# A change to a kernel

A Trainium2 kernel in Tile. Each change is traced through the code before it is run; then its result is given, and at the end why.

## The inputs

From the reference program:

~~~python
D_MODEL = 1024
BATCH = 1
SEQ = 512
DEPTH = 2
HGRN_HEADS = 4
HGRN_DK = D_MODEL // (2 * HGRN_HEADS)
HGRN_DV = D_MODEL // (2 * HGRN_HEADS)
RET_HEADS = 4
RET_DK = D_MODEL // (2 * RET_HEADS)
RET_DV = D_MODEL // (2 * RET_HEADS)
LIN_CHUNK = 64
EVEN_COLS = [HGRN_HEADS * HGRN_DK, HGRN_HEADS * HGRN_DK, HGRN_HEADS * HGRN_DV, HGRN_HEADS * HGRN_DV,
             RET_HEADS * RET_DK, RET_HEADS * RET_DK, RET_HEADS * RET_DV, RET_HEADS * RET_DV]
EVEN_MIX_OUT = HGRN_HEADS * HGRN_DV + RET_HEADS * RET_DV
NSA_HD = 64
NSA_HEADS = D_MODEL // NSA_HD
NSA_KV_GROUPS = 2
CMP_BLOCK = 32
CMP_STRIDE = 16
SLC_BLOCK = 64
SLC_TOPN = 16
WINDOW = 512
Q_BLOCK = 128
KVW = NSA_KV_GROUPS * NSA_HD
ODD_COLS = [NSA_HEADS * NSA_HD, KVW, KVW, KVW, KVW, KVW, KVW, 3 * NSA_HEADS]
FFN_HIDDEN = ((8 * D_MODEL // 3 + 255) // 256) * 256
N_EVEN = (DEPTH + 1) // 2
N_ODD = DEPTH // 2
RMS_EPS = 1e-6
NEG_INF = -1e30
FORCE_SCORE = 1e9
kernel_name = "hgrn2_retention_nsa_hybrid"
def setup_inputs(seed: int = 0) -> dict:
    key = jax.random.key(seed)
    ks = jax.random.split(key, 20)
    f32 = jnp.float32
    w = lambda k, shape, fan_in: jax.random.normal(k, shape, f32) * (fan_in ** -0.5)
    gain = lambda k, shape: 1.0 + 0.02 * jax.random.normal(k, shape, f32)
    even_in = sum(EVEN_COLS)
    odd_in = sum(ODD_COLS)
    return {
        'x': jax.random.normal(ks[0], (BATCH, SEQ, D_MODEL), f32),
        'mix_norm': gain(ks[1], (DEPTH, D_MODEL)),
        'ffn_norm': gain(ks[2], (DEPTH, D_MODEL)),
        'final_norm': gain(ks[3], (D_MODEL,)),
        'even_w_in': w(ks[4], (N_EVEN, D_MODEL, even_in), D_MODEL),
        'hgrn_lower_bounds': 0.1 * jax.random.normal(ks[5], (N_EVEN + 1, HGRN_HEADS * HGRN_DK), f32),
        'hgrn_out_norm': gain(ks[6], (N_EVEN, HGRN_DV)),
        'ret_out_norm': gain(ks[7], (N_EVEN, RET_DV)),
        'even_w_out': w(ks[8], (N_EVEN, EVEN_MIX_OUT, D_MODEL), EVEN_MIX_OUT),
        'odd_w_in': w(ks[9], (N_ODD, D_MODEL, odd_in), D_MODEL),
        'cmp_pos_k': 0.1 * jax.random.normal(ks[10], (N_ODD, CMP_BLOCK, NSA_HD), f32),
        'cmp_pos_v': 0.1 * jax.random.normal(ks[11], (N_ODD, CMP_BLOCK, NSA_HD), f32),
        'cmp_w1_k': w(ks[12], (N_ODD, CMP_BLOCK * NSA_HD, NSA_HD), CMP_BLOCK * NSA_HD),
        'cmp_w2_k': w(ks[13], (N_ODD, NSA_HD, NSA_HD), NSA_HD),
        'cmp_w1_v': w(ks[14], (N_ODD, CMP_BLOCK * NSA_HD, NSA_HD), CMP_BLOCK * NSA_HD),
        'cmp_w2_v': w(ks[15], (N_ODD, NSA_HD, NSA_HD), NSA_HD),
        'odd_w_out': w(ks[16], (N_ODD, NSA_HEADS * NSA_HD, D_MODEL), NSA_HEADS * NSA_HD),
        'ffn_w_gate_up': w(ks[17], (DEPTH, D_MODEL, 2 * FFN_HIDDEN), D_MODEL),
        'ffn_w_down': w(ks[18], (DEPTH, FFN_HIDDEN, D_MODEL), FFN_HIDDEN),
    }
def setup_inputs(seed=0):
    import zlib
    import numpy as np
    out = dict(_drawn_inputs(seed))
    spreads = {}
    factors = {'ffn_norm': 2.953,
     'final_norm': 9.016,
     'hgrn_lower_bounds': 8.0,
     'hgrn_out_norm': 6.027,
     'ret_out_norm': 6.029,
     'cmp_pos_k': 64.0,
     'cmp_pos_v': 8.0,
     'cmp_w1_k': 7.149,
     'cmp_w2_k': 7.677}
    for name, (base, spread) in spreads.items():
        noise = np.random.default_rng([zlib.crc32(name.encode()), seed]).standard_normal(out[name].shape)
        drawn = base * np.exp(spread * noise) if base else spread * noise
        out[name] = __import__('jax').numpy.asarray(drawn.astype(out[name].dtype))
    for name, factor in factors.items():
        out[name] = (out[name] * factor).astype(out[name].dtype)
    return out
~~~

## The kernel

This version passes the check below.

~~~python
import math
from collections import deque
import numpy as np
import concourse.bacc as bacc
import concourse.bass as bass
import concourse.tile as tile
from concourse import mybir
from concourse.bass_utils import run_bass_kernel_spmd
F32 = mybir.dt.float32
F32R = mybir.dt.float32r
U8 = mybir.dt.uint8
AF = mybir.ActivationFunctionType
ALU = mybir.AluOpType
AX = mybir.AxisListType
PSUM = bass.MemoryType.PSUM
P = 128
T = 512
D = 1024
KD = D // P
FH = 2816
NF = FH // P
GROUPS = (8, 7, 7)
WN = 1024
WS = 512
WB = 8
NT = T // P
EPS = 1e-6
NEG = -1e30
NHEAD = 16
XB = 8
QB = 10
PB = 3
SB = 3
RB = 3
LEVELS = (16, 8, 4, 2, 1)
C_GAIN = 0
C_LB = 40
C_HN = 48
C_RN = 49
C_POS = 50
C_VALID = 82
C_N = 83
class Core:
    def __init__(self, tc, io, dbg=None):
        self.tc, self.nc, self.io, self.dbg = tc, tc.nc, io, dbg
    def weight(self, ap, pool=False):
        nc = self.nc
        n = ap.shape[1]
        raw = self.wp.tile([P, WN], F32, tag="raw", name="raw", bufs=RB)
        nc.sync.dma_start(raw[:, :n], ap)
        out = []
        for o in range(0, n, WS):
            m = min(WS, n - o)
            wh = self.wp.tile([P, WS], F32R, tag="wh", name="wh", bufs=WB)
            wl = self.wp.tile([P, WS], F32R, tag="wl", name="wl", bufs=WB)
            nc.scalar.copy(wh[:, :m], raw[:, o:o + m])
            (nc.gpsimd if pool else nc.vector).tensor_tensor(wl[:, :m], raw[:, o:o + m], wh.bitcast(F32)[:, :m],
                                                             ALU.subtract)
            out.append((wh, wl))
        return out
    def mm3(self, ps, ah, al, bh, bl, start, stop):
        mm = self.nc.tensor.matmul
        mm(ps, ah, bh, start=start, stop=False)
        mm(ps, ah, bl, start=False, stop=False)
        return mm(ps, al, bh, start=False, stop=stop)
    def dense_t(self, ps, w, xs):
        n = len(xs)
        for k, (xh, xl) in enumerate(xs):
            wh, wl = w[k * P // WS]
            c = slice(k * P % WS, k * P % WS + P)
            self.mm3(ps, wh[:, c], wl[:, c], xh, xl, k == 0, k == n - 1)
    def norm_tile(self, k, h, gain, acc):
        nc = self.nc
        g = self.par[:, C_GAIN + 8 * gain + k:C_GAIN + 8 * gain + k + 1]
        xh = self.sp.tile([P, T], F32R, tag="xh", name="xh", bufs=XB)
        xl = self.sp.tile([P, T], F32R, tag="xl", name="xl", bufs=XB)
        nc.scalar.activation(xh, h, AF.Identity, scale=g)
        nc.vector.scalar_tensor_tensor(xl, h, g, xh.bitcast(F32), ALU.mult, ALU.subtract)
        self.square(k, h, acc)
        return xh, xl
    def square(self, k, h, acc):
        nc = self.nc
        if k == 0:
            nc.scalar.activation(acc, h, AF.Square)
        else:
            sq = self.sp.tile([P, T], F32, tag="tmp", name="sq", bufs=2)
            nc.scalar.activation(sq, h, AF.Square)
            nc.vector.tensor_tensor(acc, acc, sq, ALU.add)
    def rstd(self, ps, n, out):
        nc = self.nc
        t = self.sp.tile([P, T], F32, tag="tmp", name="rt", bufs=2)
        nc.scalar.activation(t, ps, AF.Ln, bias=self.eps, scale=1.0 / n)
        nc.scalar.activation(out, t, AF.Exp, scale=-0.5)
        nc.vector.scalar_tensor_tensor(t, out, -0.5 / n, out, ALU.mult, ALU.mult)
        nc.vector.scalar_tensor_tensor(t, ps, n * EPS, t, ALU.add, ALU.mult)
        nc.vector.scalar_tensor_tensor(out, t, 1.5, out, ALU.add, ALU.mult)
    def row_rstd(self, acc, psp):
        nc = self.nc
        ps = psp.tile([P, T], F32, tag="mm", name="ps_n")
        nc.tensor.matmul(ps, self.ones, acc, start=True, stop=True)
        r = self.sp.tile([P, T], F32, tag="rstd", name="rstd", bufs=1)
        self.rstd(ps, D, r)
        return r
    def token_rstd(self, r, psp):
        nc = self.nc
        ps = psp.tile([P, T], F32, tag="mm", name="ps_rt")
        for t in range(NT):
            nc.tensor.transpose(ps[:, t * P:(t + 1) * P], r[:, t * P:(t + 1) * P], self.ident)
        rt = self.sp.tile([P, NT], F32, tag="rtok", name="rtok", bufs=2)
        nc.vector.tensor_copy(rt, ps.rearrange("p (t c) -> p t c", c=P)[:, :, 0])
        return rt
    def sigmoid(self, out, z, e):
        nc = self.nc
        nc.vector.tensor_scalar(e, z, -44.0, None, ALU.max)
        nc.scalar.activation(e, e, AF.Exp, scale=-1.0)
        nc.scalar.activation(e, e, AF.Ln, bias=1.0)
        nc.vector.scalar_tensor_tensor(e, z, -1.0, e, ALU.mult, ALU.max)
        nc.scalar.activation(out, e, AF.Exp, scale=-1.0)
    def run(self):
        tc, nc, io = self.tc, self.nc, self.io
        with tc.tile_pool(name="sp", bufs=1) as sp, tc.tile_pool(name="wp", bufs=1) as wp, \
                tc.tile_pool(name="ps", bufs=2, space=PSUM) as psp:
            self.sp, self.wp, self.psp = sp, wp, psp
            self.par = sp.tile([P, C_N], F32, name="par")
            self.ident = sp.tile([P, P], F32, name="ident")
            self.ones = sp.tile([P, P], F32, name="ones")
            self.eps = sp.tile([P, 1], F32, name="eps")
            nc.scalar.preload_act_table_set("natural_log_exp_and_others")
            nc.vector.memset(self.ones, 1.0)
            nc.vector.memset(self.eps, EPS)
            nc.scalar.dma_start(self.par, io["par"])
            h = []
            for k in range(KD):
                t = sp.tile([P, T], F32, tag="h", name="h", bufs=KD)
                (nc.scalar if k % 2 else nc.sync).dma_start(t, io["x"][k])
                h.append(t)
            nc.scalar.dma_start(self.ident, io["ident"])
            self.h = h
            acc = sp.tile([P, T], F32, tag="acc", name="acc", bufs=1)
            xs = [self.norm_tile(k, h[k], 0, acc) for k in range(KD)]
            xs, acc = self.even(xs, acc)
            xs, acc = self.ffn(xs, acc, 0, 2)
            xs, acc = self.odd(xs, acc)
            self.ffn(xs, acc, 1, None)
    def residual(self, m, ps, gain, acc):
        nc = self.nc
        nc.vector.tensor_tensor(self.h[m], ps, self.h[m], ALU.add)
        if gain is None:
            self.square(m, self.h[m], acc)
            return None
        return self.norm_tile(m, self.h[m], gain, acc)
    def ffn(self, xs, acc, layer, next_gain):
        tc, nc, io, sp = self.tc, self.nc, self.io, self.sp
        with tc.tile_pool(name="fs", bufs=1) as fs, tc.tile_pool(name="fps", bufs=6, space=PSUM) as fps:
            r = None
            for half, size in enumerate(GROUPS):
                hid = []
                last = half == len(GROUPS) - 1
                for i in range(size):
                    j = sum(GROUPS[:half]) + i
                    pg = fps.tile([P, T], F32, tag="gu", name="pg")
                    self.dense_t(pg, self.weight(io["gu"][layer, 2 * j]), xs)
                    pu = fps.tile([P, T], F32, tag="gu", name="pu")
                    self.dense_t(pu, self.weight(io["gu"][layer, 2 * j + 1]), xs)
                    if r is None:
                        r = self.row_rstd(acc, self.psp)
                    g = fs.tile([P, T], F32, tag="g", name="g", bufs=2)
                    s = fs.tile([P, T], F32, tag="s", name="s", bufs=2)
                    hh = fs.tile([P, T], F32R, tag="hh", name="hh", bufs=11)
                    hl = fs.tile([P, T], F32R, tag="hl", name="hl", bufs=11)
                    nc.vector.tensor_tensor(g, pg, r, ALU.mult)
                    nc.scalar.activation(s, g, AF.Silu)
                    nc.vector.tensor_tensor(g, pu, r, ALU.mult)
                    nc.vector.tensor_tensor(g, s, g, ALU.mult)
                    nc.scalar.copy(hh, g)
                    nc.vector.tensor_tensor(hl, g, hh.bitcast(F32), ALU.subtract)
                    hid.append((hh, hl))
                out = []
                if last:
                    tc.keep_in_program_order(nc.scalar.preload_act_table_set("natural_log_exp_and_others"))
                    acc = sp.tile([P, T], F32, tag="acc", name="acc", bufs=1)
                for m in range(KD):
                    ps = self.psp.tile([P, T], F32, tag="mm", name="ps_d")
                    self.dense_t(ps, self.weight(io["dn"][layer, m, :, P * (j + 1 - size):P * (j + 1)]), hid)
                    if last:
                        out.append(self.residual(m, ps, next_gain, acc))
                    else:
                        nc.vector.tensor_tensor(self.h[m], ps, self.h[m], ALU.add)
            if next_gain is None:
                r = self.row_rstd(acc, self.psp)
                for m in range(KD):
                    o = fs.tile([P, T], F32, tag="g" if m % 2 else "s", name="o", bufs=2)
                    g = self.par[:, C_GAIN + 32 + m:C_GAIN + 33 + m]
                    nc.vector.scalar_tensor_tensor(o, self.h[m], g, r, ALU.mult, ALU.mult)
                    nc.sync.dma_start(io["out"][m], o)
            return out, acc
    def even(self, xs, acc):
        tc, nc, io, sp, psp = self.tc, self.nc, self.io, self.sp, self.psp
        with tc.tile_pool(name="es", bufs=1) as es, tc.tile_pool(name="eps", bufs=2, space=PSUM) as ep:
            self.es, self.ep = es, ep
            masks = es.tile([P, len(LEVELS) + 1, P], U8, name="masks")
            scan = es.tile([P, T], F32, name="scan")
            nc.scalar.dma_start(scan, io["scan"])
            for i in range(2):
                m = self.etile("dec", 2)
                nc.scalar.dma_start(m[:, :3 * P], io["masks"][:, 3 * P * i:3 * P * (i + 1)])
                nc.vector.tensor_copy(masks[:, 3 * i:3 * i + 3], m[:, :3 * P].rearrange("p (l c) -> p l c", c=P))
            self.masks, self.scan = masks, scan
            lb = es.tile([P, 4], F32, name="lb")
            oml = es.tile([P, 4], F32, name="oml")
            noml = es.tile([P, 4], F32, name="noml")
            b0 = self.par[:, C_LB:C_LB + 4]
            b1 = self.par[:, C_LB + 4:C_LB + 8]
            nc.vector.tensor_tensor(lb, b0, b1, ALU.max)
            nc.vector.tensor_tensor(oml, b1, lb, ALU.subtract)
            nc.vector.tensor_tensor(lb, b0, lb, ALU.subtract)
            nc.scalar.activation(oml, oml, AF.Exp)
            nc.scalar.activation(lb, lb, AF.Exp)
            nc.vector.tensor_tensor(oml, oml, lb, ALU.add)
            nc.vector.reciprocal(oml, oml)
            nc.vector.tensor_tensor(lb, lb, oml, ALU.mult)
            nc.vector.tensor_scalar(oml, lb, -1.0, 1.0, ALU.mult, ALU.add)
            nc.vector.tensor_scalar(noml, oml, -1.0, None, ALU.mult)
            self.lb, self.oml, self.noml = lb, oml, noml
            st = {}
            wq = {"h": deque(), "r": deque()}
            def advance(which, n):
                work = wq[which]
                while n and work:
                    try:
                        next(work[0])
                        n -= 1
                    except StopIteration:
                        work.popleft()
            def proj(col):
                ps = psp.tile([P, T], F32, tag="mm", name="ps_e")
                self.dense_t(ps, self.weight(io["ein"][col]), xs)
                return ps
            ps = proj(4)
            r = self.row_rstd(acc, psp)
            rt = self.token_rstd(r, psp)
            self.r = r
            def values(src, name):
                v = es.tile([P, NT, T], F32, name=name)
                pss = [psp.tile([P, T], F32, tag="mm", name="ps_v") if t < 2 else
                       ep.tile([P, T], F32, tag="lv", name="ps_v") for t in range(NT)]
                for c in range(4):
                    w = self.weight(src[c])
                    for t in range(NT):
                        tok = slice(t * P, (t + 1) * P)
                        for i in range(2):
                            k = 2 * c + i
                            xh, xl = xs[k]
                            self.mm3(pss[t], xh[:, tok], xl[:, tok], *w[i], k == 0, k == 7)
                for t in range(NT):
                    nc.scalar.activation(v[:, t], pss[t], AF.Identity, scale=rt[:, t:t + 1])
                return v
            def rqk(name, col):
                t = es.tile([P, T], F32, tag=name, name=name, bufs=2)
                nc.vector.tensor_tensor(t, proj(col), r, ALU.mult)
                return t
            self.hgrn_f(0, ps, st)
            for item in ("q0", "V", "f1", "q1", "g0", "f2", "q2", "g1", "f3", "q3", "W", "k0", "g2", "r0", "g4", "g3", "k1",
                         "r1", "g5", "k2", "r2", "g6", "k3", "r3", "g7"):
                op, i = item[0], int(item[1:] or 0)
                if op == "f":
                    self.hgrn_f(i, proj(4 + i), st)
                elif op == "q":
                    self.hgrn_q(i, proj(i), st)
                    if i:
                        wq["h"].append(self.hgrn(i, st))
                elif op == "V":
                    st["hv"] = values(io["ehv"], "hv")
                    wq["h"].append(self.hgrn(0, st))
                elif op == "W":
                    st["rv"] = values(io["erv"], "rv")
                elif op == "g":
                    self.gate(i, proj(12 + i if i < 4 else 24 + i), st)
                elif op == "k":
                    st["rk", i] = rqk("rk", 20 + i)
                elif op == "r":
                    st["rq", i] = rqk("rq", 16 + i)
                    wq["r"].append(self.retention(i, st))
                advance("h", 8 if op in "VW" else 4)
                advance("r", 2)
            advance("h", 1000)
            advance("r", 1000)
            outs = []
            for i in range(8):
                oh = sp.tile([P, T], F32R, tag="xh", name="oh", bufs=XB)
                ol = sp.tile([P, T], F32R, tag="xl", name="ol", bufs=XB)
                nc.scalar.copy(oh, st["gate", i])
                nc.vector.tensor_tensor(ol, st["gate", i], oh.bitcast(F32), ALU.subtract)
                outs.append((oh, ol))
            acc2 = sp.tile([P, T], F32, tag="acc", name="acc", bufs=1)
            res = []
            for m in range(KD):
                ps = psp.tile([P, T], F32, tag="mm", name="ps_eo")
                self.dense_t(ps, self.weight(io["eout"][m]), outs)
                res.append(self.residual(m, ps, 1, acc2))
            return res, acc2
    def etile(self, tag, bufs, dt=F32):
        return self.es.tile([P, T], dt, tag=tag, name=tag, bufs=bufs)
    def hgrn_f(self, hd, ps, st):
        nc = self.nc
        col = slice(hd, hd + 1)
        z = self.etile("z", 2)
        e = self.etile("e", 2)
        k = self.etile("hk", 3)
        c = self.etile("hc", 3)
        nc.vector.tensor_tensor(z, ps, self.r, ALU.mult)
        self.sigmoid(z, z, e)
        nc.scalar.activation(e, z, AF.Ln, bias=self.lb[:, col], scale=self.oml[:, col])
        nc.vector.tensor_scalar(k, z, self.noml[:, col], self.oml[:, col], ALU.mult, ALU.add)
        nc.vector.tensor_tensor_scan(c, self.scan, e, 0.0, ALU.mult, ALU.add)
        st["k", hd], st["c", hd] = k, c
    def hgrn_q(self, hd, ps, st):
        nc = self.nc
        z = self.etile("z", 2)
        e = self.etile("e", 2)
        q = self.etile("hq", 3)
        nc.vector.tensor_tensor(q, ps, self.r, ALU.mult)
        self.sigmoid(z, q, e)
        nc.vector.tensor_tensor(q, q, z, ALU.mult)
        st["q", hd] = q
    def gate(self, idx, ps, st):
        nc = self.nc
        z = self.etile("z", 2)
        e = self.etile("e", 2)
        g = self.etile("gate", 8)
        nc.vector.tensor_tensor(g, ps, self.r, ALU.mult)
        self.sigmoid(z, g, e)
        nc.vector.tensor_tensor(g, g, z, ALU.mult)
        st["gate", idx] = g
    def hgrn(self, hd, st):
        nc, es, ep = self.nc, self.es, self.ep
        mm = nc.tensor.matmul
        q, k, c = st["q", hd], st["k", hd], st["c", hd]
        at = [es.tile([P, T - P * b], F32, tag=f"at{b}", name="at", bufs=2) for b in range(NT)]
        for b in range(NT):
            nc.gpsimd.memset(at[b][:, :P], 0.0)
        yield
        def level(s):
            z = self.etile("zz", 2)
            e = self.etile("ee", 2)
            v4 = lambda a: a.rearrange("p (n two s) -> p n two s", two=2, s=s)
            c4, e4, z4 = v4(c), v4(e), v4(z)
            n = T // (2 * s)
            mid = c4[:, :, 0, s - 1:s].broadcast_to([P, n, s])
            nc.vector.tensor_tensor(e4[:, :, 0], mid, c4[:, :, 0], ALU.subtract)
            nc.vector.tensor_tensor(e4[:, :, 1], c4[:, :, 1], mid, ALU.subtract)
            nc.scalar.activation(e, e, AF.Exp)
            nc.vector.tensor_tensor(z4[:, :, 0], e4[:, :, 0], v4(k)[:, :, 0], ALU.mult)
            nc.vector.tensor_tensor(z4[:, :, 1], e4[:, :, 1], v4(q)[:, :, 1], ALU.mult)
            return z
        for s in (64, 32):
            z = level(s)
            yield
            ps = ep.tile([P, T], F32, tag="lv", name="ps_l")
            for b in range(NT):
                for u in range(0, P, 2 * s):
                    o = b * P + u
                    mm(ps[u:u + s, b * P + u + s:b * P + u + 2 * s], z[:, o:o + s], z[:, o + s:o + 2 * s],
                       start=True, stop=True)
            for b in range(NT):
                for u in range(0, P, 2 * s):
                    nc.vector.tensor_copy(at[b][u:u + s, u + s:u + 2 * s],
                                          ps[u:u + s, b * P + u + s:b * P + u + 2 * s])
            yield
        for i, s in enumerate(LEVELS + (0,)):
            if s:
                z = level(s)
                yield
            ps = ep.tile([P, T], F32, tag="lv", name="ps_l")
            for b in range(NT):
                o = slice(b * P, (b + 1) * P)
                if s:
                    mm(ps[:, o], z[:, o], z[:, o], start=True, stop=True)
                else:
                    mm(ps[:, o], k[:, o], q[:, o], start=True, stop=True)
            for b in range(NT):
                nc.vector.copy_predicated(at[b][:, :P], self.masks[:, i], ps[:, b * P:(b + 1) * P])
            yield
        c3 = c.rearrange("p (t s) -> p t s", s=P)
        e = self.etile("ee", 2)
        kr = self.etile("zz", 2)
        qp = self.etile("qp", 1)
        g = es.tile([P, NT], F32, tag="g", name="g", bufs=2)
        last = c3[:, :, P - 1:P].broadcast_to([P, NT, P])
        nc.vector.tensor_tensor(e.rearrange("p (t s) -> p t s", s=P), last, c3, ALU.subtract)
        nc.scalar.activation(e, e, AF.Exp)
        nc.vector.tensor_tensor(kr, e, k, ALU.mult)
        nc.scalar.activation(qp, c, AF.Exp)
        nc.vector.tensor_tensor(qp, qp, q, ALU.mult)
        nc.scalar.activation(g, c3[:, :, P - 1], AF.Exp)
        q2 = self.etile("qp2", 1)
        t2, t3 = slice(2 * P, 3 * P), slice(3 * P, 4 * P)
        nc.vector.tensor_scalar(q2[:, t2], qp[:, t2], g[:, 1:2], None, ALU.mult)
        nc.vector.tensor_scalar(q2[:, :P], qp[:, t3], g[:, 2:3], None, ALU.mult)
        nc.vector.tensor_scalar(q2[:, t3], q2[:, :P], g[:, 1:2], None, ALU.mult)
        yield
        for b in range(NT - 1):
            ps = ep.tile([P, T], F32, tag="lv", name="ps_i")
            kk = kr[:, b * P:(b + 1) * P]
            if b == 0:
                mm(ps[:, :P], kk, qp[:, P:2 * P], start=True, stop=True)
                mm(ps[:, P:3 * P], kk, q2[:, 2 * P:], start=True, stop=True)
            elif b == 1:
                mm(ps[:, :P], kk, qp[:, t2], start=True, stop=True)
                mm(ps[:, P:2 * P], kk, q2[:, :P], start=True, stop=True)
            else:
                mm(ps[:, :P], kk, qp[:, t3], start=True, stop=True)
            nc.scalar.copy(at[b][:, P:], ps[:, :T - P * (b + 1)])
        yield
        yield from self.head_out(hd, at, st["hv"], hd, C_HN, st)
    def retention(self, hd, st):
        nc, es, ep = self.nc, self.es, self.ep
        q, k = st["rq", hd], st["rk", hd]
        at = []
        dec = self.etile("dec", 2)
        nc.sync.dma_start(dec, self.io["dec"][hd])
        for b in range(NT):
            n = T - P * b
            ps = ep.tile([P, T], F32, tag="lv", name="ps_r")
            nc.tensor.matmul(ps[:, :n], k[:, b * P:(b + 1) * P], q[:, b * P:], start=True, stop=True)
            a = es.tile([P, n], F32, tag=f"at{b}", name="at", bufs=2)
            nc.vector.tensor_tensor(a, ps[:, :n], dec[:, :n], ALU.mult)
            at.append(a)
            yield
        yield from self.head_out(4 + hd, at, st["rv"], hd, C_RN, st)
    def head_out(self, idx, at, v, hd, gain, st):
        nc, es, ep = self.nc, self.es, self.ep
        po = ep.tile([P, T], F32, tag="po", name="po")
        for b in range(NT):
            nc.tensor.matmul(po[:, b * P:], v[:, b, hd * P:(hd + 1) * P], at[b], start=b == 0, stop=b == NT - 1)
        sq = self.etile("e", 2)
        nc.scalar.activation(sq, po, AF.Square)
        pn = ep.tile([P, T], F32, tag="pn", name="pn")
        nc.tensor.matmul(pn, self.ones, sq, start=True, stop=True)
        rr = self.etile("rr", 1)
        self.rstd(pn, P, rr)
        o = self.etile("ot", 1)
        nc.vector.tensor_tensor(o, po, rr, ALU.mult)
        z = st["gate", idx]
        nc.vector.scalar_tensor_tensor(z, o, self.par[:, gain:gain + 1], z, ALU.mult, ALU.mult)
        yield
    def odd(self, xs, acc):
        tc, nc, io, sp, psp = self.tc, self.nc, self.io, self.sp, self.psp
        with tc.tile_pool(name="os", bufs=1) as os_, tc.tile_pool(name="ops", bufs=2, space=PSUM) as op:
            self.os, self.op = os_, op
            vt = {}
            for br in "sw":
                for p in "hl":
                    t = os_.tile([P, NT, 192], F32R, name=f"v{br}{p}")
                    nc.gpsimd.memset(t.bitcast(F32)[:, :, 64:128], 0.0)
                    vt[br, p] = t
            kc = os_.tile([P, 64], F32, name="kc")
            nc.gpsimd.memset(kc, 0.0)
            vc = {p: os_.tile([P, P], F32R, name=f"vc{p}") for p in "hl"}
            for p in "hl":
                nc.gpsimd.memset(vc[p].bitcast(F32), 0.0)
            kk = [tuple(os_.tile([P, 2, T], F32R, name=f"k{p}{g}") for p in "hl") for g in range(2)]
            v3 = os_.tile([P, 2, 192], F32, name="v3")
            nc.gpsimd.memset(v3[:, :, 64:128], 0.0)
            gates = os_.tile([P, NT, 48], F32, name="gates")
            g3 = gates.rearrange("p t (h b) -> p t h b", b=3)
            def proj(col):
                ps = psp.tile([P, T], F32, tag="mm", name="ps_o") if col > 2 else \
                    op.tile([P, T], F32, tag="S", name="ps_o", bufs=3)
                self.dense_t(ps, self.weight(io["oin"][col], col > 5), xs)
                return ps
            with tc.tile_pool(name="oe", bufs=1) as oe:
                self.oe = oe
                w1 = [oe.tile([P, 8, P], F32, tag="w1", name="w1", bufs=2) for _ in range(2)]
                w2 = oe.tile([64, 2, 64], F32, name="w2")
                for i in range(2):
                    nc.scalar.dma_start(w1[i], io["w1"][i])
                nc.scalar.dma_start(w2, io["w2"])
                r = rt = None
                for col, name in ((0, "ck"), (1, "cv"), (2, "s"), (3, "w")):
                    ps = proj(col)
                    if r is None:
                        r = self.row_rstd(acc, psp)
                        rt = self.token_rstd(r, psp)
                    z = oe.tile([P, T], F32, tag="z", name="z", bufs=3)
                    nc.vector.tensor_tensor(z, ps, r, ALU.mult)
                    if name[0] == "c":
                        self.compress(name == "cv", z, w1[col], w2, kc, vc)
                    else:
                        for g in range(2):
                            self.keys(z, g, *[a[:, int(name == "w")] for a in kk[g]])
                pss = [psp.tile([P, T], F32, tag="mm", name="ps_v") if t < 2 else
                       op.tile([P, T], F32, tag="S", name="ps_v", bufs=3) for t in range(NT)]
                for k in range(KD):
                    (wh, wl), = self.weight(io["otok"][k])
                    xh, xl = xs[k]
                    for t in range(NT):
                        tok = slice(t * P, (t + 1) * P)
                        self.mm3(pss[t][:, :304], xh[:, tok], xl[:, tok], wh[:, :304], wl[:, :304], k == 0, k == 7)
                vv = lambda a: a.rearrange("p (g d) -> p g d", d=64)
                for t in range(NT):
                    v = oe.tile([P, 304], F32, tag="vz", name="vz", bufs=2)
                    nc.scalar.activation(v, pss[t][:, :304], AF.Identity, scale=rt[:, t:t + 1])
                    for i, br in enumerate("sw"):
                        src = vv(v[:, i * P:(i + 1) * P])
                        vh, vl = vt[br, "h"][:, t], vt[br, "l"][:, t]
                        nc.scalar.copy(vv(vh)[:, 0::2], src)
                        nc.vector.tensor_tensor(vv(vl)[:, 0::2], src, vv(vh.bitcast(F32))[:, 0::2], ALU.subtract)
                        if t == NT - 1:
                            nc.vector.tensor_copy(vv(v3[:, i])[:, 0::2], src)
                    nc.vector.tensor_copy(gates[:, t], v[:, 256:304])
                ge = oe.tile([P, NT, 48], F32, name="ge")
                self.sigmoid(gates, gates, ge)
                nc.vector.tensor_scalar(g3[:, 0, :, 0], g3[:, 0, :, 0], self.par[:, C_VALID:C_VALID + 1], None, ALU.mult)
            with tc.tile_pool(name="ol", bufs=1) as ol_:
                self.ol = ol_
                qz = []
                def query_tile(pr):
                    ps = proj(4 + pr)
                    z = ol_.tile([P, T], F32, tag="qz", name="qz", bufs=QB)
                    nc.vector.scalar_tensor_tensor(z, ps, 0.125, r, ALU.mult, ALU.mult)
                    qz.append(z)
                for pr in range(2):
                    query_tile(pr)
                outs = []
                later = deque()
                def values(pr, g, probs, st):
                    if g == 0:
                        st["po"] = op.tile([P, T], F32, tag="po", name="po", bufs=1)
                        c = slice(64 * (pr % 2), 64 * (pr % 2) + 64)
                        pch, pcl = st["cmp"]
                        self.mm3(st["po"], vc["h"][c], vc["l"][c], pch[c], pcl[c], True, False)
                    po = st["po"]
                    yield from self.head_values(probs, vt, v3, 64 * g, po, g == 1)
                    if g == 1:
                        o = ol_.tile([P, T], F32, tag="qz", name="o", bufs=QB)
                        nc.scalar.copy(o, po)
                        outs.append(o)
                st = {}
                for pr in range(8):
                    if pr % 2 == 0:
                        st = {"cmp": self.cmp_probs(pr // 2, qz, kc, gates)}
                    for g in range(2):
                        hd = g * 8 + pr
                        q = self.query(qz[pr], g)
                        bias = ol_.tile([P, T], F32, tag="bias", name="bias", bufs=2)
                        nc.sync.dma_start(bias, io["bias"][hd])
                        probs = {}
                        prev = values(*later.popleft()) if later else iter(())
                        for _ in self.head_probs(q, kk[g], bias, g3[:, :, hd, 1:3], probs):
                            next(prev, None)
                            next(prev, None)
                        for _ in prev:
                            pass
                        later.append((pr, g, probs, st))
                        if g == 0 and pr + 2 < 8:
                            query_tile(pr + 2)
                for _ in values(*later.popleft()):
                    pass
                for i, o in enumerate(outs):
                    oh = sp.tile([P, T], F32R, tag="xh", name="oh", bufs=XB)
                    ol = sp.tile([P, T], F32R, tag="xl", name="ol", bufs=XB)
                    nc.scalar.copy(oh, o)
                    nc.vector.tensor_tensor(ol, o, oh.bitcast(F32), ALU.subtract)
                    outs[i] = (oh, ol)
            acc2 = sp.tile([P, T], F32, tag="acc", name="acc", bufs=1)
            res = []
            for m in range(KD):
                ps = psp.tile([P, T], F32, tag="mm", name="ps_oo")
                self.dense_t(ps, self.weight(io["oout"][m]), outs)
                res.append(self.residual(m, ps, 3, acc2))
            return res, acc2
    def keys(self, z, g, kh, kl):
        nc = self.nc
        own = slice(g * 64, (g + 1) * 64)
        for o in (slice(0, 64), slice(64, P)):
            nc.scalar.copy(kh[o], z[own])
        for o in (slice(0, 64), slice(64, P)):
            nc.vector.tensor_tensor(kl[o], z[own], kh.bitcast(F32)[own], ALU.subtract)
    def query(self, z, g):
        nc = self.nc
        q = self.ol.tile([P, T], F32R, tag="q", name="q", bufs=3)
        own, other = slice(g * 64, g * 64 + 64), slice(64 - g * 64, P - g * 64)
        nc.scalar.copy(q[own], z[own])
        nc.gpsimd.tensor_tensor(q[other], z[own], q.bitcast(F32)[own], ALU.subtract)
        return q
    def compress(self, is_v, z, w1, w2, kc, vc):
        nc, os_, op = self.nc, self.oe, self.op
        i = int(is_v)
        x = os_.tile([P, 8, 66], F32, tag="cx", name="cx", bufs=1)
        for g in range(2):
            for par in range(2):
                src = z[g * 64:(g + 1) * 64].rearrange("p (c m q) -> p m q c", m=8, q=2)[:, :, par]
                nc.vector.tensor_copy(x[par * 64:(par + 1) * 64, :, g * 32:(g + 1) * 32], src)
        nc.vector.tensor_copy(x[:, :, 64:66], self.par[:, C_POS + 16 * i:C_POS + 16 * i + 16].rearrange(
            "p (m two) -> p m two", two=2))
        ps = op.tile([P, T], F32, tag="S", name="ps_c", bufs=3)
        for m in range(8):
            nc.tensor.matmul(ps[:, :66], w1[:, m], x[:, m], start=m == 0, stop=m == 7)
        hi = os_.tile([64, 66], F32, tag="chi", name="chi", bufs=2)
        pc = os_.tile([64, 1], F32, tag="cpc", name="cpc", bufs=2)
        u = os_.tile([64, 2, 31], F32, tag="cu", name="cu", bufs=2)
        e = os_.tile([64, 2, 31], F32, tag="ce", name="ce", bufs=2)
        s = os_.tile([64, 2, 31], F32, tag="cs", name="cs", bufs=2)
        nc.scalar.copy(hi, ps[64:, :66])
        nc.vector.tensor_tensor(pc, ps[:64, 64:65], hi[:, 65:66], ALU.add)
        nc.vector.scalar_tensor_tensor(u, ps[:64, :64].rearrange("p (g c) -> p g c", c=32)[:, :, :31], pc,
                                       hi[:, :64].rearrange("p (g c) -> p g c", c=32)[:, :, 1:], ALU.add, ALU.add)
        self.sigmoid(s, u, e)
        nc.vector.tensor_tensor(u, u, s, ALU.mult)
        ps2 = op.tile([P, T], F32, tag="S", name="ps_c2", bufs=3)
        if not is_v:
            nc.tensor.matmul(ps2[:64, :62], w2[:, 0], u.rearrange("p g c -> p (g c)"), start=True, stop=True)
            nc.vector.tensor_copy(kc[:64, :31], ps2[:64, :31])
            nc.vector.tensor_copy(kc[64:, 32:63], ps2[:64, 31:62])
            return
        for g in range(2):
            nc.tensor.matmul(ps2[:31, g * 64:(g + 1) * 64], u[:, g], w2[:, 1], start=True, stop=True)
        v = os_.tile([31, P], F32, tag="cvv", name="cvv", bufs=1)
        vh = os_.tile([31, P], F32R, tag="cvh", name="cvh", bufs=1)
        vl = os_.tile([31, P], F32R, tag="cvl", name="cvl", bufs=1)
        nc.vector.tensor_copy(v, ps2[:31, :P])
        nc.scalar.copy(vh, v)
        nc.vector.tensor_tensor(vl, v, vh.bitcast(F32), ALU.subtract)
        for j in range(4):
            g = slice(64 * (j % 2), 64 * (j % 2) + 64)
            nc.vector.tensor_copy(vc["h"][32 * j:32 * j + 31, g], vh.bitcast(F32)[:, g])
            nc.vector.tensor_copy(vc["l"][32 * j:32 * j + 31, g], vl.bitcast(F32)[:, g])
    def cmp_probs(self, quad, qz, kc, gates):
        nc, os_, op = self.nc, self.ol, self.op
        ps = op.tile([P, T], F32, tag="S", name="ps_cs", bufs=3)
        for t in range(NT):
            for j in range(2):
                nc.tensor.matmul(ps[:, t * P + j * 64:t * P + j * 64 + 64], qz[2 * quad + j][:, t * P:(t + 1) * P], kc,
                                 start=True, stop=True)
        s = os_.tile([P, T], F32, tag="cs4", name="cs4", bufs=1)
        m = os_.tile([P, 16], F32, tag="cm", name="cm", bufs=2)
        w = os_.tile([P, 16], F32, tag="cw", name="cw", bufs=2)
        v3 = lambda a: a.rearrange("p (n c) -> p n c", c=32)
        bc = lambda a: a.unsqueeze(2).broadcast_to([P, 16, 32])
        cb = os_.tile([P, T], F32, tag="cb", name="cb", bufs=1)
        nc.sync.dma_start(cb, self.io["cbias"][quad])
        nc.vector.tensor_tensor(s, ps, cb, ALU.add)
        nc.vector.tensor_reduce(m, v3(s), AX.X, ALU.max)
        nc.vector.tensor_tensor(v3(s), v3(s), bc(m), ALU.subtract)
        nc.scalar.activation(s, s, AF.Exp)
        nc.vector.tensor_reduce(w, v3(s), AX.X, ALU.add)
        nc.vector.reciprocal(w, w)
        gv = gates.rearrange("p t (g r b) -> p t r g b", g=2, b=3)[:, :, 2 * quad:2 * quad + 2, :, 0]
        nc.vector.tensor_tensor(w.rearrange("p (t r g) -> p t r g", t=NT, r=2),
                                w.rearrange("p (t r g) -> p t r g", t=NT, r=2), gv, ALU.mult)
        nc.vector.tensor_tensor(v3(s), v3(s), bc(w), ALU.mult)
        pt = op.tile([P, T], F32, tag="pt", name="pt_c")
        for t in range(NT):
            nc.tensor.transpose(pt[:, t * P:(t + 1) * P], s[:, t * P:(t + 1) * P], self.ident)
        ph = os_.tile([P, T], F32R, tag="pch", name="pch", bufs=1)
        pl = os_.tile([P, T], F32R, tag="pcl", name="pcl", bufs=1)
        nc.scalar.copy(ph, pt)
        nc.vector.tensor_tensor(pl, pt, ph.bitcast(F32), ALU.subtract)
        return ph, pl
    def head_probs(self, q, k, bias, gate, pr):
        nc, os_, op = self.nc, self.ol, self.op
        kh, kl = k
        mx = os_.tile([P, NT, 2], F32, tag="mx", name="mx", bufs=3)
        sm = os_.tile([P, NT, 2], F32, tag="sm", name="sm", bufs=3)
        def scores(t, br):
            n = P * (t + 1)
            qq = q[:, t * P:(t + 1) * P]
            ps = op.tile([P, T], F32, tag="S", name="ps_s", bufs=SB)
            dst = ps[:, :len(br) * n].rearrange("p (b k) -> p b k", b=len(br))
            ks = slice(br[0], br[-1] + 1)
            nc.tensor.matmul(dst, qq, kh[:, ks, :n], start=True, stop=False)
            nc.tensor.matmul(dst, qq, kl[:, ks, :n], start=False, stop=True)
            for b in br:
                p = os_.tile([P, n], F32, tag=f"p{t}", name="p", bufs=PB)
                m = mx[:, t, b:b + 1]
                nc.vector.tensor_tensor_reduce(p, dst[:, b - br[0]], bias[:, T - n:], -1.0, 3e38, ALU.add, ALU.min, m)
                nc.scalar.activation(p, p, AF.Exp, bias=m, scale=-1.0, accum_out=sm[:, t, b:b + 1])
                pr[b, t] = p
        def scale(b):
            nc.vector.reciprocal(sm[:, :, b], sm[:, :, b])
            nc.vector.tensor_tensor(sm[:, :, b], sm[:, :, b], gate[:, :, b], ALU.mult)
            for t in range(NT):
                nc.gpsimd.tensor_scalar(pr[b, t], pr[b, t], sm[:, t, b:b + 1], 1.0, ALU.mult, ALU.mult)
        scores(0, (0, 1))
        scores(1, (0, 1))
        yield
        scores(2, (0,))
        scores(3, (0,))
        scale(0)
        yield
        scores(2, (1,))
        scores(3, (1,))
        yield
        scale(1)
        yield
    def head_values(self, pr, vt, v3, off, po, last):
        nc, os_, op = self.nc, self.ol, self.op
        for b, br in enumerate("sw"):
            vh, vl = vt[br, "h"], vt[br, "l"]
            vs = slice(off, off + P)
            pt = None
            for c in range(NT):
                n = T - P * c
                if c < 3:
                    pt = op.tile([P, T], F32, tag="pt", name="pt")
                    o = 0
                else:
                    o = 2 * P
                for t in range(c, NT):
                    nc.tensor.transpose(pt[:, o + (t - c) * P:o + (t - c + 1) * P], pr[b, t][:, c * P:(c + 1) * P],
                                        self.ident)
                if c < 3:
                    ph = os_.tile([P, n], F32R, tag=f"ph{c}", name="ph", bufs=2)
                    pl = os_.tile([P, n], F32R, tag=f"pl{c}", name="pl", bufs=2)
                    nc.scalar.copy(ph, pt[:, :n])
                    nc.vector.tensor_tensor(pl, pt[:, :n], ph.bitcast(F32), ALU.subtract)
                    self.mm3(po[:, c * P:], vh[:, c, vs], vl[:, c, vs], ph, pl, False, False)
                else:
                    pf = os_.tile([P, n], F32, tag="pf", name="pf", bufs=2)
                    nc.scalar.copy(pf, pt[:, o:o + n])
                    nc.tensor.matmul(po[:, c * P:], v3[:, b, vs], pf, start=False, stop=last and b == 1)
                yield
def _cols(w):
    k, m = w.shape
    return w.reshape(k // P, P, m // P, P).transpose(2, 1, 0, 3).reshape(m // P, P, k)
def _rows(w, per):
    k, n = w.shape
    return w.reshape(k // (P * per), per, P, n).transpose(0, 2, 1, 3).reshape(k // (P * per), P, per * n)
def _tiles(v):
    return v.reshape(-1, P).T
def _arrays(i):
    f = np.float32
    a = {k: np.asarray(v) for k, v in i.items()}
    out = {}
    out["x"] = a["x"][0].T.reshape(KD, P, T)
    ein = a["even_w_in"][0]
    out["ein"] = _cols(ein)
    out["ehv"] = _rows(ein[:, 1024:1536], 2)
    out["erv"] = _rows(ein[:, 3072:3584], 2)
    out["eout"] = _cols(a["even_w_out"][0])
    gu = a["ffn_w_gate_up"].reshape(2, D, 2, NF, P).transpose(0, 1, 3, 2, 4).reshape(2, D, 2 * FH)
    out["gu"] = np.stack([_cols(gu[l]) for l in range(2)])
    out["dn"] = np.stack([_cols(w) for w in a["ffn_w_down"]])
    oin = a["odd_w_in"][0]
    wq = oin[:, :1024].reshape(D, 2, 8, 64).transpose(0, 2, 1, 3).reshape(D, 1024)
    c = lambda s, n=128: oin[:, s:s + n]
    out["oin"] = _cols(np.concatenate([c(1024), c(1152), c(1280), c(1536), wq], 1))
    out["otok"] = _rows(np.concatenate([c(1408), c(1664), c(1792, 48)], 1), 1)
    wo = a["odd_w_out"][0].reshape(2, 8, 64, D).transpose(1, 0, 2, 3).reshape(1024, D)
    out["oout"] = _cols(wo)
    def w1(w):
        w = w.reshape(2, 8, 2, 64, 64)
        return w.transpose(2, 3, 1, 0, 4).reshape(P, 8, P)
    out["w1"] = np.stack([w1(a["cmp_w1_k"][0]), w1(a["cmp_w1_v"][0])])
    out["w2"] = np.stack([a["cmp_w2_k"][0], a["cmp_w2_v"][0]], 1)
    pos = lambda p: p.reshape(2, 8, 2, 64).transpose(2, 3, 1, 0).reshape(P, 16)
    valid = (np.arange(P) >= 31).astype(f)[:, None]
    gains = [a["mix_norm"][0], a["ffn_norm"][0], a["mix_norm"][1], a["ffn_norm"][1], a["final_norm"]]
    out["par"] = np.concatenate(
        [_tiles(g) for g in gains] + [_tiles(a["hgrn_lower_bounds"].reshape(-1)),
                                      a["hgrn_out_norm"].T, a["ret_out_norm"].T,
                                      pos(a["cmp_pos_k"][0]), pos(a["cmp_pos_v"][0]), valid], 1)
    out["ident"] = np.eye(P, dtype=f)
    out["scan"] = np.tile((np.arange(T) % P != 0).astype(f), (P, 1))
    j, q = np.arange(P)[:, None], np.arange(P)[None, :]
    ms = []
    for s in LEVELS:
        ms.append((j // (2 * s) == q // (2 * s)) & (j % (2 * s) < s) & (q % (2 * s) >= s))
    ms.append(j == q)
    out["masks"] = np.stack(ms, 1).reshape(P, -1).astype(f)
    lg = np.log(1.0 - np.exp2(-5.0 - np.arange(4)))
    rel = np.arange(T)[None, :] - np.arange(P)[:, None]
    out["dec"] = np.stack([np.where(rel >= 0, np.exp(np.maximum(rel, 0) * g), 0.0) * P ** -0.5 for g in lg]).astype(f)
    slopes = np.exp2(-8.0 * np.arange(1, NHEAD + 1) / NHEAD)
    dist = np.arange(P)[:, None] + 384 - np.arange(T)[None, :]
    out["bias"] = np.stack([np.where(dist >= 0, -s * dist, NEG) for s in slopes]).astype(f)
    t = (np.arange(P)[:, None] + P * np.arange(NT)[None, :])[:, :, None]
    end = 16 * np.arange(32) + 31
    dc = (t - end[None, None, :])
    ok = (dc >= 0) & (np.arange(32) < 31)
    cb = np.zeros((P, 4, NT, 2, 2, 32))
    for quad in range(4):
        for r in range(2):
            for g in range(2):
                cb[:, quad, :, r, g] = np.where(ok, -slopes[g * 8 + 2 * quad + r] * dc, NEG)
    out["cbias"] = cb.reshape(P, 4, T).transpose(1, 0, 2).astype(f)
    return {k: np.ascontiguousarray(v) for k, v in out.items()}
def kernel(**inputs):
    arrays = _arrays(inputs)
    nc = bacc.Bacc("TRN2", target_bir_lowering=False, num_devices=1)
    io = {k: nc.dram_tensor(f"in_{k}", v.shape, mybir.dt.from_np(v.dtype), kind="ExternalInput").ap()
          for k, v in arrays.items()}
    io["out"] = nc.dram_tensor("out", (KD, P, T), F32, kind="ExternalOutput").ap()
    with tile.TileContext(nc, schedule_with_timeline_sim=True) as tc:
        Core(tc, io).run()
    res = run_bass_kernel_spmd(nc, [{f"in_{k}": v for k, v in arrays.items()}], core_ids=[0])
    o = np.asarray(res.results[0]["out"])
    return np.ascontiguousarray(o.reshape(D, T).T).reshape(1, T, D)
~~~

## The check

Each version is built for the chip and then run in the instruction-level simulator with its race detector on. The run must end, and the outputs must be finite and agree with the reference within bounds. A version can fail by a data race, a semaphore race, a deadlock, NaN or inf, wrong values, a read of memory that it has not written, or a refusal by the build. The simulator fills memory that was never written with NaN and refuses most reads of bytes that still belong to an earlier tile. Tile gives a tile its slot at its first write; tiles of one tag take their slots in the order in which the code first writes them, while other ready work may be reordered; a deadlock over slots is found when the kernel is built.

## Change 1, to the kernel above

~~~diff
--- before.py
+++ after.py
@@ -43,6 +43,7 @@
 class Core:
     def __init__(self, tc, io, dbg=None):
         self.tc, self.nc, self.io, self.dbg = tc, tc.nc, io, dbg
+        self.turn = 0
     def weight(self, ap, pool=False):
         nc = self.nc
         n = ap.shape[1]
@@ -58,6 +59,8 @@
                                                              ALU.subtract)
             out.append((wh, wl))
         return out
+    def bank(self, i, name):
+        return self.psp.tile([P, T], F32, tag=f"m{i % 2}", name=name, bufs=1)
     def mm3(self, ps, ah, al, bh, bl, start, stop):
         mm = self.nc.tensor.matmul
         mm(ps, ah, bh, start=start, stop=False)
@@ -96,14 +99,14 @@
         nc.vector.scalar_tensor_tensor(out, t, 1.5, out, ALU.add, ALU.mult)
     def row_rstd(self, acc, psp):
         nc = self.nc
-        ps = psp.tile([P, T], F32, tag="mm", name="ps_n")
+        ps = self.bank(1, "ps_n")
         nc.tensor.matmul(ps, self.ones, acc, start=True, stop=True)
         r = self.sp.tile([P, T], F32, tag="rstd", name="rstd", bufs=1)
         self.rstd(ps, D, r)
         return r
     def token_rstd(self, r, psp):
         nc = self.nc
-        ps = psp.tile([P, T], F32, tag="mm", name="ps_rt")
+        ps = self.bank(1, "ps_rt")
         for t in range(NT):
             nc.tensor.transpose(ps[:, t * P:(t + 1) * P], r[:, t * P:(t + 1) * P], self.ident)
         rt = self.sp.tile([P, NT], F32, tag="rtok", name="rtok", bufs=2)
@@ -180,7 +183,7 @@
                     tc.keep_in_program_order(nc.scalar.preload_act_table_set("natural_log_exp_and_others"))
                     acc = sp.tile([P, T], F32, tag="acc", name="acc", bufs=1)
                 for m in range(KD):
-                    ps = self.psp.tile([P, T], F32, tag="mm", name="ps_d")
+                    ps = self.bank(m, "ps_d")
                     self.dense_t(ps, self.weight(io["dn"][layer, m, :, P * (j + 1 - size):P * (j + 1)]), hid)
                     if last:
                         out.append(self.residual(m, ps, next_gain, acc))
@@ -233,7 +236,8 @@
                     except StopIteration:
                         work.popleft()
             def proj(col):
-                ps = psp.tile([P, T], F32, tag="mm", name="ps_e")
+                self.turn ^= 1
+                ps = self.bank(self.turn, "ps_e")
                 self.dense_t(ps, self.weight(io["ein"][col]), xs)
                 return ps
             ps = proj(4)
@@ -242,7 +246,7 @@
             self.r = r
             def values(src, name):
                 v = es.tile([P, NT, T], F32, name=name)
-                pss = [psp.tile([P, T], F32, tag="mm", name="ps_v") if t < 2 else
+                pss = [self.bank(t, "ps_v") if t < 2 else
                        ep.tile([P, T], F32, tag="lv", name="ps_v") for t in range(NT)]
                 for c in range(4):
                     w = self.weight(src[c])
@@ -295,7 +299,7 @@
             acc2 = sp.tile([P, T], F32, tag="acc", name="acc", bufs=1)
             res = []
             for m in range(KD):
-                ps = psp.tile([P, T], F32, tag="mm", name="ps_eo")
+                ps = self.bank(m, "ps_eo")
                 self.dense_t(ps, self.weight(io["eout"][m]), outs)
                 res.append(self.residual(m, ps, 1, acc2))
             return res, acc2
@@ -465,7 +469,7 @@
             gates = os_.tile([P, NT, 48], F32, name="gates")
             g3 = gates.rearrange("p t (h b) -> p t h b", b=3)
             def proj(col):
-                ps = psp.tile([P, T], F32, tag="mm", name="ps_o") if col > 2 else \
+                ps = self.bank(0, "ps_o") if col > 2 else \
                     op.tile([P, T], F32, tag="S", name="ps_o", bufs=3)
                 self.dense_t(ps, self.weight(io["oin"][col], col > 5), xs)
                 return ps
@@ -489,7 +493,7 @@
                     else:
                         for g in range(2):
                             self.keys(z, g, *[a[:, int(name == "w")] for a in kk[g]])
-                pss = [psp.tile([P, T], F32, tag="mm", name="ps_v") if t < 2 else
+                pss = [self.bank(t, "ps_v") if t < 2 else
                        op.tile([P, T], F32, tag="S", name="ps_v", bufs=3) for t in range(NT)]
                 for k in range(KD):
                     (wh, wl), = self.weight(io["otok"][k])
@@ -566,8 +570,13 @@
             acc2 = sp.tile([P, T], F32, tag="acc", name="acc", bufs=1)
             res = []
             for m in range(KD):
-                ps = psp.tile([P, T], F32, tag="mm", name="ps_oo")
-                self.dense_t(ps, self.weight(io["oout"][m]), outs)
+                ps = self.bank(m, "ps_oo")
+                w = self.weight(io["oout"][m])
+                if m == 1:
+                    with tc.issue_after(self.last):
+                        self.dense_t(ps, w, outs)
+                else:
+                    self.dense_t(ps, w, outs)
                 res.append(self.residual(m, ps, 3, acc2))
             return res, acc2
     def keys(self, z, g, kh, kl):
@@ -666,7 +675,7 @@
         def scores(t, br):
             n = P * (t + 1)
             qq = q[:, t * P:(t + 1) * P]
-            ps = op.tile([P, T], F32, tag="S", name="ps_s", bufs=SB)
+            ps = self.bank(1, "ps_s") if t == 1 else op.tile([P, T], F32, tag="S", name="ps_s", bufs=SB)
             dst = ps[:, :len(br) * n].rearrange("p (b k) -> p b k", b=len(br))
             ks = slice(br[0], br[-1] + 1)
             nc.tensor.matmul(dst, qq, kh[:, ks, :n], start=True, stop=False)
@@ -719,7 +728,8 @@
                 else:
                     pf = os_.tile([P, n], F32, tag="pf", name="pf", bufs=2)
                     nc.scalar.copy(pf, pt[:, o:o + n])
-                    nc.tensor.matmul(po[:, c * P:], v3[:, b, vs], pf, start=False, stop=last and b == 1)
+                    self.last = nc.tensor.matmul(po[:, c * P:], v3[:, b, vs], pf, start=False,
+                                                 stop=last and b == 1).ins
                 yield
 def _cols(w):
     k, m = w.shape
~~~

### Trace

Step 1. The hunks in order.
- `__init__` adds `self.turn = 0`.
- `bank(i, name)` allocates a [P, T] F32 PSUM tile from `self.psp` under tag `m0` or `m1`, `bufs=1` each.
- `row_rstd` and `token_rstd` move from tag `mm` to `bank(1, ...)`.
- The down projection `ps_d` in `ffn` moves to `bank(m, ...)`.
- `proj` in `even` flips `self.turn` and takes `bank(self.turn, "ps_e")`.
- `values` in `even`: the first two accumulators are `bank(0)` and `bank(1)`.
- `ps_eo` goes to `bank(m, ...)`.
- `proj` in `odd`: columns above 2 go to `bank(0)`.
- `pss` in `odd`: t = 0 and 1 go to `bank(0)` and `bank(1)`.
- `ps_oo` goes to `bank(m, ...)`, and the matmuls for m == 1 sit under `tc.issue_after(self.last)`.
- `scores` with t == 1 takes `bank(1, "ps_s")` in place of tag `S`.
- `head_values` stores `self.last` from the c == 3 matmul.

Step 2. PSUM space. Does any use of tag `mm` remain, adding two more banks? The old users were `ps_n`, `ps_rt`, `ps_d`, `ps_e`, `ps_v` (even), `ps_eo`, `ps_o`, `ps_v` (odd) and `ps_oo`. All nine are in the diff. Thus `psp` holds m0 + m1 = 2 banks. With `ffn`: 2 + 6 = 8. With `even`: 2 + lv 2 + po 2 + pn 2 = 8. With `odd`: 2 + S 3 + po 1 + pt 2 = 8. The Trainium skill's PSUM page gives 8 banks of 2 KiB per partition, and each [P, 512] F32 tile is one bank. It fits.

Step 3. The new names. `self.psp` is set at the top of `run`, before `even`. `self.turn` is set in `__init__`. `self.last` is set in `head_values` for every head, and all heads finish before the `ps_oo` loop. The exact form of `.ins` and of the argument of `issue_after` is not settled by the printed lines, so nothing is concluded from it.

Step 4. `even`, the first trips, by hand. `run` calls `self.even(xs, acc)` before any other user of the two tags, so m0 and m1 are both free.

The first call is `ps = proj(4)`. `self.turn ^= 1` makes turn 0 into 1, and `self.bank(self.turn, "ps_e")` gives tag `m1`. `dense_t` writes it with 8 × 3 = 24 matmuls. The only slot of m1 now belongs to this `ps_e`.

The next line is `r = self.row_rstd(acc, psp)`. Inside, `ps = self.bank(1, "ps_n")` is again tag `m1`, and `nc.tensor.matmul(ps, self.ones, acc, start=True, stop=True)` is its first write. That write needs the one slot of m1, hence the release of `ps_e`.

Question: what releases `ps_e`? Its release depends on all its accessors. Besides the matmuls there is one reader, reached by `self.hgrn_f(0, ps, st)`: `nc.vector.tensor_tensor(z, ps, self.r, ALU.mult)`. That line needs `self.r`, which is the `r` of `row_rstd`.

Question: can `r` be ready without `ps_n`? `self.rstd(ps, D, r)` reads `ps_n` in `nc.scalar.activation(t, ps, AF.Ln, ...)`, then writes `out` from `t`. Every value of `r` descends from `ps_n`. No.

So the chain closes on itself: `ps_n`'s matmul waits for the m1 slot, the slot waits for the multiply in `hgrn_f`, the multiply waits for `r`, and `r` waits for `ps_n`'s matmul.

Step 5. Could a reordering break the ring? If `ps_n` were written first, it would take m1, produce `r`, and let go. But first writes within one tag keep the code's order, and the code writes `ps_e` in `dense_t` before `ps_n`. A second slot would also break it, as the old tag `mm` with two slots did: `ps_e` in one, `ps_n` in the other, then `ps_rt` after `ps_n`. With `bufs=1` per tag, m0 lies idle here and cannot be used, since the tag is fixed by the index 1. Had `turn` started so that `proj(4)` took m0, the ring would not exist; the starting value 0 and the flip before use give 1. The cycle depends on no timing.

Step 6. `token_rstd` in the same place takes m1 after `ps_n`. Its transposes read `r`, and `r`'s last reader of `ps_n` is in `rstd`, so by itself this pair is in order. It only stands behind the ring of step 4.

Step 7. The remaining trips of `even`, supposing the ring were absent. `q0` flips to m0, `V` takes m0 and m1, `f1` flips to m1, `q1` to m0. Each `ps_e` is read by a multiply with an `r` that is already made, and `values` ends in four activations with `rt`. No later use waits on its own successor. The `ps_eo` loop alternates m0 and m1 and each is read by `residual`. These close.

Step 8. `ffn`. `pg` and `pu` are in `fps`, not in `psp`, so `row_rstd` on m1 waits only for the last earlier m1 tile, whose reader `residual` needs no new `r`. The loop `bank(m, "ps_d")` runs m0, m1, ..., m1 at m = 7, each read by an add into `self.h[m]`. The final `row_rstd` with `next_gain is None` follows `ps_d` at m = 7, read by `residual`, from which `acc` comes. No ring there.

Step 9. `odd`. Column 0 goes to tag `S`, so the unread `ps_o` does not hold m1 when `row_rstd` asks for `bank(1)`. That is exactly the separation which `even` lacks. `ps_rt` follows `ps_n` on m1 and closes as in step 6. Column 3 takes m0 and is read into `z` with `r` ready; `pss[0]` then takes m0 and `pss[1]` takes m1, both read by the activation into `v`. In the head loop, `query_tile` uses only m0, and `scores(1, (0, 1))` uses m1, with 2 × 256 = 512 columns, one bank. Its readers are the two `tensor_tensor_reduce` lines, which wait on `bias` and on slots of `p1` (3 buffers, unchanged). Tag `S` has one user fewer.

Step 10. `ps_oo` with m == 1: the extra edges run from `self.last`, a TensorE matmul traced earlier, to later TensorE matmuls. Those already need `outs`, which needs `po` complete. The edge points forward in the code and adds no cycle.

Step 11. Weighing. Operand kinds, partitions and shapes are unaltered, and bank totals are 8. The single fault found is the ring on the one-slot tag `m1` between `ps_e` of `proj(4)` and `ps_n` in `row_rstd`. It holds on every schedule, and it is a slot cycle, so it would be met while the kernel is built, before any simulated value exists. The forecast is a deadlock.

Verdict before the run: it deadlocks (chance of passing: 3 in 100).

### Result

The version deadlocked.

~~~text
DeadlockException: Deadlock detected!
Tile at_1157 (needed by I-1161, InstMemset from kernel.py::345) is waiting for a slot of tag 'at0' of pool 'es' (bufs=2); all of that tag's slots are held by at_426, at_745.
Tile at_1158 (needed by I-1162, InstMemset from kernel.py::345) is waiting for a slot of tag 'at1' of pool 'es' (bufs=2); all of that tag's slots are held by at_427, at_746.
Tile at_1159 (needed by I-1163, InstMemset from kernel.py::345) is waiting for a slot of tag 'at2' of pool 'es' (bufs=2); all of that tag's slots are held by at_428, at_747.
Tile at_1160 (needed by I-1164, InstMemset from kernel.py::345) is waiting for a slot of tag 'at3' of pool 'es' (bufs=2); all of that tag's slots are held by at_429, at_748.
Tile ps_n_207 (needed by I-208, InstMatmult from kernel.py::103) is waiting for a slot of tag 'm1' of pool 'ps' (bufs=1); all of that tag's slots are held by ps_e_172.
Tile dec_2140 (needed by I-2141, InstDMACopy from kernel.py::425) is waiting for a slot of tag 'dec' (without tag= or offset=, a tile's tag is its name) of pool 'es' (bufs=2); all of that tag's slots are held by dec_1626, dec_1984.
Tile ps_v_282 (needed by I-296, InstMatmult from kernel.py::66) is waiting for a slot of tag 'm0' of pool 'ps' (bufs=1); all of that tag's slots are held by ps_e_236.
Tile wh_500 (needed by I-502, InstTensorCopy from kernel.py::57) is waiting for a slot of tag 'wh' (without tag= or offset=, a tile's tag is its name) of pool 'wp' (bufs=8); all of that tag's slots are held by wh_288, wh_292, wh_322, wh_326, wh_356, wh_360, wh_390, wh_394.
Tile raw_754 (needed by I-755, InstDMACopy from kernel.py::51) is waiting for a slot of tag 'raw' (without tag= or offset=, a tile's tag is its name) of pool 'wp' (bufs=3); all of that tag's slots are held by raw_498, raw_578, raw_657.
If the tiles on a line above must be live at the same time, raise bufs= for their tag or give some of them another tag.
[cut]
~~~

## Trying a fix

Step 4 found this ring: `ps_n_207` waits for the one slot of `m1`, held by `ps_e_172`, the tile of `proj(4)`. The repair tried puts that tile on `m0`; starting `turn` at 1 does so and keeps the alternation and both one-slot tags.

~~~diff
--- before.py
+++ after.py
@@ -44,5 +44,5 @@
     def __init__(self, tc, io, dbg=None):
         self.tc, self.nc, self.io, self.dbg = tc, tc.nc, io, dbg
-        self.turn = 0
+        self.turn = 1
     def weight(self, ap, pool=False):
         nc = self.nc
~~~

`proj(4)` now takes `m0`, so `ps_n` finds `m1` free, makes `r`, and `ps_rt` follows it. `q0` then takes `m1`, and `V` takes both tags after readers that have their `r`. PSUM stays at 8 banks. The remaining risk is in `odd`, which the build may not have cleared: the form of `issue_after(self.last)` and the single slot of `m1` under the head loop, whose readers also wait for `p1`. No ring shows there. Chance of passing: 87 in 100.

The patched version passed the check.

The patched version passed: the slot cycle at `proj(4)` is gone, and the forecast's doubts about `odd` did not come true in the check. It was not run on a chip. The patch cures the fault for the check and keeps both one-slot tags and the alternation. It adds no explicit edge; it only changes which of the two tags each `ps_e` takes, so that `ps_n` no longer waits for the `ps_e` of `proj(4)` and `q0` now follows `ps_rt` on `m1`. Moving `self.turn ^= 1` below the `self.bank(self.turn, "ps_e")` line would give the same tags; no run tested that.

## Why change 1 failed

The rule, from the checker's stated slot behaviour: tiles of one tag are first written in code order, and with one slot the next tile waits until every accessor of the previous one is done. No reader of a tile may therefore depend on the next tile of its tag. Before the change, tag `mm` had two slots, so the unread `ps_e` and `ps_n` could be live together in the same order of lines.

On a chip. The build stops while the instructions are being ordered, so no program exists and nothing reaches a chip.

The trace in hindsight. Step 4 decided it, and the pair it derived on `m1` is the pair in the message. Step 5 correctly named the starting value of `turn`, the very value that the repair changes.

Two slips. In step 9, "the two `tensor_tensor_reduce` lines" is one line, run twice by `for b in br` with `br` = (0, 1). Its 512 columns and the 3 buffers of `p1` recount correctly, as do the 24 matmuls of step 4 and the 8 banks of step 2. In step 10, "Those already need `outs`, which needs `po` complete" holds only for the 24 matmuls of m == 1 taken together: the first of them read `outs[0]` alone, which of all the `po` tiles needs only that of the first pair, so the edge from `self.last` does add an order. It still points forward in the code, and nothing that `self.last` needs waits for the matmuls of m == 1, so the conclusion of that step stands.

Step 3 left the form of `.ins` and of the argument of `issue_after` open. The patched version keeps both, along with the bank uses of steps 8 to 10, so those doubts are settled for the check. Of step 7 it keeps `values` and `ps_eo`, while the trips through `proj` run with `m0` and `m1` swapped. The trace named no second fault, and the run showed none.

To carry over. When a shared two-slot PSUM tag is split into two one-slot tags chosen by index or toggle, work out the tag of the first tiles from the starting value, and check that no tile's reader depends on a later tile of the same tag.
